# A change to a kernel

A Trainium2 kernel in Tile for eight cores. Each change is traced through the code before it is run; then its result is given, and at the end why.

## The inputs

From the reference program:

~~~python
D_MODEL = 1024
BATCH = 1
SEQ = 512
DEPTH = 1
HEAD_DIM = 64
N_DIFF_HEADS = 4
DIFF_V_DIM = 2 * HEAD_DIM
DIFF_QK_WIDTH = N_DIFF_HEADS * 2 * HEAD_DIM
DIFF_WIDTH = N_DIFF_HEADS * DIFF_V_DIM
N_FOX_HEADS = 8
FOX_WIDTH = N_FOX_HEADS * HEAD_DIM
MIX_WIDTH = DIFF_WIDTH + FOX_WIDTH
IN_PROJ_WIDTH = 2 * DIFF_QK_WIDTH + DIFF_WIDTH + 3 * FOX_WIDTH + N_FOX_HEADS
SPLIT_POINTS = (DIFF_QK_WIDTH, 2 * DIFF_QK_WIDTH, 2 * DIFF_QK_WIDTH + DIFF_WIDTH,
                2 * DIFF_QK_WIDTH + DIFF_WIDTH + FOX_WIDTH,
                2 * DIFF_QK_WIDTH + DIFF_WIDTH + 2 * FOX_WIDTH,
                2 * DIFF_QK_WIDTH + DIFF_WIDTH + 3 * FOX_WIDTH)
Q_BLOCK = 128
N_BUCKETS = 32
MAX_DISTANCE = 128
PEER_HEADS = 8
PEER_QUERY_DIM = 256
PEER_HALF_DIM = PEER_QUERY_DIM // 2
PEER_N_KEYS = 128
PEER_N_EXPERTS = PEER_N_KEYS * PEER_N_KEYS
PEER_TOPK = 16
PEER_CHUNK = 128
EPS = 1e-6
NEG_INF = -1e30
kernel_name = "hymba_diff_fox_peer_block"
def setup_float32(seed: int = 0) -> dict:
    key = jax.random.key(0)
    ks = jax.random.split(key, 24)
    D = D_MODEL
    nrm = lambda k, shape, s: jax.random.normal(k, shape, jnp.float32) * s
    gain = lambda k, shape: 1.0 + nrm(k, shape, 0.02)
    return {
        "x": nrm(ks[0], (BATCH, SEQ, D), 1.0),
        "c": nrm(ks[1], (BATCH, D), 1.0),
        "rel_bias": nrm(ks[2], (N_BUCKETS, N_DIFF_HEADS), 0.5),
        "w_ada": nrm(ks[3], (DEPTH, D, 6 * D), 0.5 * D ** -0.5),
        "b_ada": nrm(ks[4], (DEPTH, 6 * D), 0.02),
        "g_pre_mix": gain(ks[5], (DEPTH, D)),
        "g_post_mix": gain(ks[6], (DEPTH, D)),
        "w_in": nrm(ks[7], (DEPTH, D, IN_PROJ_WIDTH), D ** -0.5),
        "b_f": 1.0 + nrm(ks[8], (DEPTH, N_FOX_HEADS), 0.5),
        "lam_q1": nrm(ks[9], (DEPTH, HEAD_DIM), 0.1),
        "lam_k1": nrm(ks[10], (DEPTH, HEAD_DIM), 0.1),
        "lam_q2": nrm(ks[11], (DEPTH, HEAD_DIM), 0.1),
        "lam_k2": nrm(ks[12], (DEPTH, HEAD_DIM), 0.1),
        "g_subln": gain(ks[13], (DEPTH, DIFF_V_DIM)),
        "w_o": nrm(ks[14], (DEPTH, MIX_WIDTH, D), MIX_WIDTH ** -0.5),
        "g_pre_ffn": gain(ks[15], (DEPTH, D)),
        "g_post_ffn": gain(ks[16], (DEPTH, D)),
        "w_pq": nrm(ks[17], (DEPTH, D, PEER_HEADS * PEER_QUERY_DIM), D ** -0.5),
        "sub_keys": nrm(ks[18], (DEPTH, 2, PEER_N_KEYS, PEER_HALF_DIM), PEER_HALF_DIM ** -0.5),
        "peer_u": nrm(ks[19], (DEPTH, PEER_N_EXPERTS, D), D ** -0.5),
        "peer_v": nrm(ks[20], (DEPTH, PEER_N_EXPERTS, D), D ** -0.5),
    }
def setup_float32(seed=0):
    import zlib
    import numpy as np
    out = dict(_drawn_inputs(seed))
    spreads = {}
    factors = {'lam_q1': 3.218, 'lam_k1': 5.74, 'g_post_ffn': 8.0}
    for name, (base, spread) in spreads.items():
        noise = np.random.default_rng([zlib.crc32(name.encode()), seed]).standard_normal(out[name].shape)
        drawn = base * np.exp(spread * noise) if base else spread * noise
        out[name] = __import__('jax').numpy.asarray(drawn.astype(out[name].dtype))
    for name, factor in factors.items():
        out[name] = (out[name] * factor).astype(out[name].dtype)
    return out
def setup_inputs():
    return {k: jnp.asarray(v).astype(jnp.bfloat16) for k, v in setup_float32(0).items()}
~~~

## The kernel

This version passes the check below. Parts that the changes do not touch are left out, as marked.

~~~python
import math
import numpy as np
import concourse.bass as bass
from concourse import mybir
F32 = mybir.dt.float32
F32R = mybir.dt.float32r
BF = mybir.dt.bfloat16
U32 = mybir.dt.uint32
ALU = mybir.AluOpType
ACTF = mybir.ActivationFunctionType
AX = mybir.AxisListType
CORES = [list(range(8))]
EPS = 1e-6
NEG = -1e30
ALL8 = ("core_a", "core_b", "hbm")
def input_shard_spec():
    return {
        "w_ada": (None, ALL8, None),
        "c": (None, ALL8),
        "peer_u": (None, ALL8, None),
        "peer_v": (None, ALL8, None),
    }
def _bucket(dist):
    d = max(dist, 1)
    if dist < 16:
        return dist
    return min(31, 16 + int(math.log(d / 16.0) / math.log(8.0) * 16 + 1e-9))
def _constants():
    import ml_dtypes
# ... lines 30 to 34 left out
    iota = np.tile(np.arange(128), (128, 1))
    oh = np.zeros((33, 640), np.float32)
    for v in range(640):
        oh[_bucket(511 - v) if v <= 511 else 32, v] = 1.0
    bf = ml_dtypes.bfloat16
    return {
        "identF": ident,
        "blkF": blk,
        "identB": ident.astype(bf),
        "restB": np.concatenate([mask, iota, tri, ones], axis=1).astype(bf),
        "oh": oh.astype(bf),
    }
def kernel(tc, ins, outs):
    nc = tc.nc
    out = outs[0]
    pid = nc.partition_id()
    V, S, G, T, SP = nc.vector, nc.scalar, nc.gpsimd, nc.tensor, nc.sync
    cd = {k: nc.inline_tensor(v, name="const_" + k) for k, v in _constants().items()}
    with (
        tc.sbuf_pool(name="sb", bufs=1) as sb,
        tc.psum_pool(name="ps", bufs=1) as pp,
        tc.tile_pool(name="dr", bufs=1, space=bass.MemoryType.DRAM) as dr,
        tc.manual_schedule(),
    ):
        PSB = {"sp": 2, "tp": 2, "op": 1, "up": 1, "m1": 1, "m2": 1}
        def tile(shape, dt, name, tag="", bufs=None):
            if tag:
                return sb.tile(shape, dt, name=name, tag=tag, bufs=bufs)
            return sb.tile(shape, dt, name=name)
        def bank(name, tag, dt=F32):
            return pp.tile([128, 512 if dt == F32 else 1024], dt, name=name, tag=tag, bufs=PSB[tag])
        def exchange(dst, src, shared, **kw):
            with tc.collective(replica_groups=CORES, shared_outs=shared, sems=1) as cc:
                inc = cc.remote_dma_broadcast_einops(dst, src, remote_sem=cc.sems[0], **kw)
                cc.wait_inc(cc.sems[0], inc, acquire=shared)
        def rstd_of(dst, src, n):
            S.activation(dst, src, ACTF.Ln, bias=epsT[:], scale=1.0 / n)
            S.activation(dst, dst, ACTF.Exp, scale=-0.5)
        S.preload_act_table_set("natural_log_exp_and_others")
        cT = tile([128, 1], BF, "cT")
        SP.dma_start(out=cT[:], in_=ins["c"][0, :].unsqueeze(1))
        wada1 = tile([128, 2048], BF, "wada1", tag="e4")
        SP.dma_start(out=wada1[:], in_=ins["w_ada"][0, :, 0:2048])
        x_sb = tile([128, 4, 1024], BF, "x_sb", tag="x_sb")
        for tt in range(4):
            SP.dma_start(out=x_sb[:, tt, :], in_=ins["x"][0, tt * 128:(tt + 1) * 128, :])
        identTB = tile([128, 128], BF, "identTB")
        SP.dma_start(out=identTB[:], in_=cd["identB"][:, :])
        win = tile([128, 8, 450], BF, "win", tag="win")
        wsrc = ins["w_in"][0].rearrange("(k p) c -> p k c", p=128)
        p64 = pid * 64
        wcols = (
            (0, 1536 + p64, 64),
            (64, p64, 64),
            (128, 2048 + p64, 64),
            (192, 512 + p64, 64),
            (256, 2560 + p64, 64),
            (320, 1024 + (pid // 2) * 128, 128),
            (448, 3072 + pid, 1),
        )
        def load_win(n):
            dst, src, w = wcols[n]
            SP.dma_start(out=win[:, :, dst:dst + w], in_=wsrc[:, :, bass.ds(src, w)])
        ohT = tile([33, 640], BF, "ohT")
        rb = tile([33, 1], BF, "rb")
        vecs = tile([56, 128], BF, "vecs", tag="lj")
        SP.dma_start(out=ohT[:], in_=cd["oh"][:, :])
        SP.dma_start(out=rb[0:32, :], in_=ins["rel_bias"][:, bass.ds(pid // 2, 1)])
        SP.dma_start(out=vecs[0:8, :], in_=ins["g_pre_mix"][0, :].rearrange("(k p) -> k p", p=128))
        SP.dma_start(out=vecs[8:56, :], in_=ins["b_ada"][0, :].rearrange("(k p) -> k p", p=128))
        gate_d = dr.tile([4, 8], BF, name="gate_d")
        def hold(n, ap):
            SP.dma_start(out=gate_d[n:n + 1, :], in_=ap)
        identB, ohB = identTB[:], ohT[:]
        identT = tile([128, 128], F32, "identT")
        G.tensor_copy(identT[:], identB)
        identF = identT[:]
        epsT = tile([128, 1], F32, "epsT")
        V.memset(epsT[:], EPS)
        zrow = tile([1, 256], BF, "zrow")
        V.memset(zrow[:], 0.0)
        eT = tile([128, 32], F32, "eT")
        V.memset(eT[:], math.e)
        nhT = tile([128, 1], F32, "nhT")
        V.memset(nhT[:], -0.5)
        sg = tile([128, 4], F32, "sg")
        V.tensor_scalar(sg[:, 0:1], cT[:], -1.0, 80.0, ALU.mult, ALU.min)
        S.activation(sg[:, 1:2], sg[:, 0:1], ACTF.Exp)
        V.tensor_scalar(sg[:, 1:2], sg[:, 1:2], 1.0, None, ALU.add)
        V.reciprocal(sg[:, 2:3], sg[:, 1:2])
        V.tensor_tensor(sg[:, 3:4], sg[:, 2:3], cT[:], ALU.mult)
        shl = tile([128, 2], BF, "shl")
        V.tensor_copy(shl[:, 0:1], sg[:, 3:4])
        V.tensor_tensor(shl[:, 1:2], sg[:, 3:4], shl[:, 0:1], ALU.subtract)
        ssq = tile([128, 4], F32, "ssq")
        junk = tile([128, 1024], BF, "junk", tag="kT")
        junk2 = tile([128, 1024], BF, "junk2", tag="cumB")
        def stat(tt):
            if tt % 2 == 0:
                S.activation(junk[:], x_sb[:, tt, :], ACTF.Square, accum_out=ssq[:, tt:tt + 1])
            else:
                V.tensor_tensor_reduce(junk2[:], x_sb[:, tt, :], x_sb[:, tt, :], 1.0, 0.0, ALU.mult, ALU.add, ssq[:, tt:tt + 1])
        def mod_part(w, n, name):
            m_ps = bank(name + "ps", "m2")
            for j in range(n):
                T.matmul(m_ps[:, j * 2:j * 2 + 2], lhsT=w[:, j * 128:(j + 1) * 128], rhs=shl[:], start=True, stop=True)
            loc = tile([128, n], F32, name + "l")
            V.tensor_reduce(loc[:], m_ps[:, 0:2 * n].rearrange("p (j t) -> p j t", t=2), AX.X, ALU.add)
            every = tile([128, 8, n], F32, name + "a")
            exchange(every[:], loc[:], [every[:]], repeat="R p f -> S p R f")
            if n == 16:
                hold(3, loc[0:1, 0:4].bitcast(BF))
                for i in range(4):
                    load_win(i)
            return every
        mod1 = mod_part(wada1, 16, "mo1")
        wm_ps = bank("wm_ps", "op")
        for n in range(40):
            T.matmul(wm_ps[:, 0:128], lhsT=x_sb[:, 0, 0:128], rhs=x_sb[:, 0, 128:256], start=True, stop=True)
        for tt in range(3):
            stat(tt)
        ssq2 = tile([128, 2], F32, "ssq2")
        S.activation(junk[:, 0:512], x_sb[:, 3, 0:512], ACTF.Square, accum_out=ssq2[:, 0:1])
        V.tensor_tensor_reduce(
            junk2[:, 0:512], x_sb[:, 3, 512:1024], x_sb[:, 3, 512:1024], 1.0, 0.0, ALU.mult, ALU.add, ssq2[:, 1:2]
        )
        V.tensor_tensor(ssq[:, 3:4], ssq2[:, 0:1], ssq2[:, 1:2], ALU.add)
        rbB = tile([33, 128], BF, "rbB")
        V.memset(rbB[32:33, :], NEG)
        V.tensor_copy(rbB[0:32, :], rb[0:32, :].broadcast_to([32, 128]))
        rv = tile([128, 640], F32, "rv", tag="vS")
        rps = [bank("rp", "up"), bank("rp", "m1")]
        for n, (o, w) in enumerate(((0, 512), (512, 128))):
            T.matmul(rps[n][:, 0:w], lhsT=rbB[:], rhs=ohB[:, o:o + w], start=True, stop=True)
        vT_ps = bank("vT_ps", "m2", BF)
        T.transpose(vT_ps[:, 0:56], vecs[:], identB[0:56, 0:56])
        warm_ps = bank("warm", "op")
        for n in range(16):
            T.matmul(warm_ps[:, 0:128], lhsT=x_sb[:, 0, 0:128], rhs=x_sb[:, 0, 128:256], start=True, stop=True)
        rst = tile([128, 4], F32, "rst")
        rstd_of(rst[:], ssq[:], 1024)
        dg = tile([128, 4, 2, 128], BF, "dg", tag="kT")
        for tt in range(4):
            S.activation(dg[:, tt, 0, :], identB, ACTF.Copy, scale=rst[:, tt:tt + 1])
            V.scalar_tensor_tensor(dg[:, tt, 1, :], identB, rst[:, tt:tt + 1], dg[:, tt, 0, :], ALU.mult, ALU.subtract)
        vT = tile([128, 80], F32, "vT")
        V.tensor_copy(vT[:, 24:80], vT_ps[:, 0:56])
        gpost1, gpre2, gpost2, gpre1 = (vT[:, i * 8:i * 8 + 8] for i in range(4))
        for n, (o, w) in enumerate(((0, 512), (512, 128))):
            V.tensor_copy(rv[:, o:o + w], rps[n][:, 0:w])
        rv_d = dr.tile([128 * 640], F32, name="rv_d")
        SP.dma_start(out=rv_d[:].rearrange("(p w) -> p w", w=640), in_=rv[:])
        for n in range(4, 7):
            load_win(n)
        bfc = tile([128, 1], BF, "bfc")
        SP.dma_start(out=bfc[:], in_=ins["b_f"][0:1, bass.ds(pid, 1)].broadcast_to([128, 1]))
        hT = tile([128, 8, 512], F32R, "hT", tag="t16a")
        xtags = ("sp", "tp", "m2", "sp", "tp", "m1")
        xps = {}
        def xmat(k):
            xp = bank("xp", xtags[k % 6])
            xps[k] = xp
            for tt in range(4):
                for z in range(2):
                    T.matmul(
                        xp[:, tt * 128:(tt + 1) * 128],
                        lhsT=x_sb[:, tt, k * 128:(k + 1) * 128],
                        rhs=dg[:, tt, z, :],
                        start=z == 0,
                        stop=z == 1,
                    )
        def xevac(k):
            xp = xps[k]
            if k % 2 == 0:
                S.activation(hT[:, k, :], xp[:], ACTF.Identity, bias=sh1[:, k:k + 1], scale=a1[:, k:k + 1])
            else:
                V.tensor_scalar(hT[:, k, :], xp[:], a1[:, k:k + 1], sh1[:, k:k + 1], ALU.mult, ALU.add)
        for k in range(6):
            xmat(k)
        mod = tile([128, 48], F32, "mod")
        V.tensor_reduce(mod[:, 0:16], mod1[:].rearrange("p r j -> p j r"), AX.X, ALU.add)
        V.tensor_tensor(mod[:, 0:16], mod[:, 0:16], vT[:, 32:48], ALU.add)
        sh1, sc1, gt1, sh2, sc2, gt2 = (mod[:, i * 8:i * 8 + 8] for i in range(6))
        mv = tile([128, 4, 8], F32, "mv")
# ... lines 219 to 224 left out
        UT = tile([128, 8, 2048], BF, "UT")
        us = [tile([128, 4, 1024], BF, f"us{i}", tag=f"wq{i}") for i in range(4)]
        wpq = []
        def load_u(e):
            SP.dma_start(out=us[e // 4][:, e % 4, :], in_=ins["peer_u"][0, e * 128:(e + 1) * 128, :])
        ups = {}
        def flip(es, tags, w=0):
            for e, tag in zip(es, tags):
                up = bank("up", tag, BF)
                ups[e] = up
                for _ in range(w):
                    T.transpose(up[:, 0:128], identB, identB)
                for k in range(8):
                    T.transpose(up[:, k * 128:(k + 1) * 128], us[e // 4][:, e % 4, k * 128:(k + 1) * 128], identB)
        def unflip(es, engs):
            for e, eng in zip(es, engs):
                dst = UT[:, :, e * 128:(e + 1) * 128]
                src = ups[e][:].rearrange("p (k c) -> p k c", k=8)
                if eng == 0:
                    V.tensor_copy(dst, src)
                else:
                    S.activation(dst, src, ACTF.Copy)
        def load_wpq(i):
            wpq.append(tile([128, 2, 2048], BF, f"wpq{i}", tag=f"wq{i}"))
            for k in range(2):
                SP.dma_start(out=wpq[i][:, k, :], in_=ins["w_pq"][0, (i * 2 + k) * 128:(i * 2 + k + 1) * 128, :])
        Tz = tile([128, 512], F32, "Tz", tag="Tz")
        SP.dma_start(out=Tz[:], in_=rv_d[127:127 + 128 * 639].rearrange("(p w) -> p w", w=639)[:, 0:512])
        load_u(0)
        load_u(1)
        blkT = tile([128, 128], F32, "blkT")
        SP.dma_start(out=blkT[:], in_=cd["blkF"][:, :])
        restB = tile([128, 512], BF, "restB")
        SP.dma_start(out=restB[:], in_=cd["restB"][:, :])
        blkF = blkT[:]
        i2 = tile([128, 128, 16], BF, "i2", tag="e4")
        maskB, iotaB, triB, onesB = (restB[:, i * 128:(i + 1) * 128] for i in range(4))
        G.tensor_copy(i2[:], iotaB.unsqueeze(2).broadcast_to([128, 128, 16]))
        for e in range(2, 12):
            load_u(e)
        wada2 = tile([128, 4096], BF, "wada2", tag="h2a")
        for hf in range(2):
            SP.dma_start(
                out=wada2[:, hf * 2048:(hf + 1) * 2048], in_=ins["w_ada"][0, :, 2048 + hf * 2048:4096 + hf * 2048]
            )
        wod = tile([128, 4, 1024], BF, "wod", tag="x_sb")
        wof = tile([128, 8, 1024], BF, "wof", tag="wof")
        for h in range(4):
            SP.dma_start(out=wod[:, h, :], in_=ins["w_o"][0, h * 128:(h + 1) * 128, :])
        wof_q = [(f, hf) for f in range(0, 8, 2) for hf in range(2)]
        def load_wof():
            f, hf = wof_q.pop(0)
            SP.dma_start(
                out=wof[hf * 64:(hf + 1) * 64, f:f + 2, :],
                in_=ins["w_o"][0, 512 + f * 64:640 + f * 64, :].rearrange("(k p) c -> p k c", p=64),
            )
        lams = tile([128, 4, 64], BF, "lams")
        gsub = tile([128, 1], BF, "gsub")
        vecs2 = tile([24, 128], BF, "vecs2")
        xo = tile([64, 1024], BF, "xo")
        skr = tile([128, 2, 128], BF, "skr")
        for n, k in enumerate(("lam_q1", "lam_k1", "lam_q2", "lam_k2")):
            SP.dma_start(out=lams[:, n, :], in_=ins[k][0:1, :].broadcast_to([128, 64]))
            load_wof()
        SP.dma_start(out=gsub[:], in_=ins["g_subln"][0, :].unsqueeze(1))
        for n, k in enumerate(("g_post_mix", "g_pre_ffn", "g_post_ffn")):
            SP.dma_start(out=vecs2[n * 8:(n + 1) * 8, :], in_=ins[k][0, :].rearrange("(k p) -> k p", p=128))
            load_wof()
        for g in range(2):
            SP.dma_start(out=xo[g * 32:(g + 1) * 32, :], in_=ins["x"][0, bass.ds(g * 256 + pid * 32, 32), :])
        load_wof()
        SP.dma_start(out=skr[:], in_=ins["sub_keys"][0].rearrange("a n d -> n a d"))
        for k in range(8):
            xevac(k)
# ... lines 299 to 303 left out
        zf = tile([128, 8, 4], F32, "zf")
        for n, (dst, sc) in enumerate(((qT, 0.125), (kT, 1.0))):
            pj = bank("pj", "sp")
            for k in range(8):
# ... lines 308 to 311 left out
        def att_q(qt, kind):
            n = (qt + 1) * 128
            qs = slice(qt * 128, n)
            pb = slice(64, 128) if kind == 0 else slice(0, 64)
            sp = bank("sp", "sp")
            T.matmul(sp[:, 0:n], lhsT=qT[pb, qs], rhs=kT[pb, 0:n], start=True, stop=kind == 0)
            if kind == 1:
                T.matmul(sp[:, qs], lhsT=identB, rhs=maskB, start=False, stop=True)
            unit[qt, kind] = sp
# ... lines 321 to 333 left out
        def att_z(qt, kind):
            n = (qt + 1) * 128
            mx, pr = unit[qt, kind]
            V.reciprocal(mx[:, 3:4], mx[:, 2:3])
            dz = tile([128, 128], F32R, "dz", tag="dz", bufs=2)
            V.tensor_scalar(dz[:], identB, mx[:, 3:4], None, ALU.mult)
            unit[qt, kind] = [mx, pr, dz]
# ... lines 341 to 350 left out
        def att_c(qt, kind):
            n = (qt + 1) * 128
            tp, pt = unit[qt, kind]
            if kind == 0:
                V.tensor_copy(pt[:, 0:n], tp[:, 0:n])
            else:
                S.activation(pt[:, 0:n], tp[:, 0:n], ACTF.Copy)
        def att_v(qt, kind):
            tp, pt = unit[qt, kind]
            op = bank("op", "op")
            vo = 128 if kind == 0 else 0
            for kb in range(qt + 1):
                T.matmul(op[:, 0:128], lhsT=vS[:, kb, vo:vo + 128], rhs=pt[:, kb * 128:(kb + 1) * 128], start=kb == 0, stop=kb == qt)
            d0 = (qt % 2) * 4
            S.activation(
                os_[qt // 2][:, d0:d0 + 4, kind, :], op[:, 0:128].rearrange("p (a b) -> p a b", a=4), ACTF.Copy
            )
        h2a = tile([128, 2, 8, 8, 32], BF, "h2a", tag="h2a")
        x1 = tile([128, 8, 64], F32, "x1")
        def b8(v):
            return v.unsqueeze(2).broadcast_to([128, 8, 32])
        def bt(v):
            return v.unsqueeze(1).broadcast_to([128, 8, 32])
        def ssq8(src, name):
            sq = tile([128, 32, 8], F32, name, tag="sq8")
            S.activation(sq[:].rearrange("p t k -> p k t"), src, ACTF.Square)
            sr_ = tile([128, 32], F32R, name + "s", tag="s8", bufs=2)
            with nc.allow_low_precision("sums accumulate in float32"):
                V.tensor_reduce(sr_[:], sq[:], AX.X, ALU.add)
            p = bank(name + "p", "m1")
            T.matmul(p[:, 0:32], lhsT=onesR[:], rhs=sr_[:], start=True, stop=True)
            return p
        def rs8(p, name):
            r = tile([128, 32], F32, name + "r", tag="r8", bufs=2)
            rstd_of(r[:], p[:, 0:32], 1024)
            return r
        st = [dict(), dict()]
        def swap(g):
            orx = tile([128, 8, 2, 32], F32, "orx", tag="orx", bufs=2)
            st[g]["orx"] = orx
            exchange(
                orx[:].rearrange("p s k t -> p s (k t)"),
                os_[g][:].rearrange("p s k t -> p s (k t)"),
                [orx[:]],
                rearrange="R p S f -> S p R f",
            )
        def seg1a(g):
            orx = st[g]["orx"]
            odc = tile([128, 4, 32], F32, "odc", tag="odc", bufs=2)
            ov = orx[:].rearrange("p (h m) k t -> p h m k t", m=2)
            V.scalar_tensor_tensor(odc[:], ov[:, :, 1, 0, :], nlam[:], ov[:, :, 0, 0, :], ALU.mult, ALU.add)
            fhl = tile([128, 8, 32], BF, "fhl", tag="fhl", bufs=2)
            S.activation(fhl[:], orx[:, :, 1, :], ACTF.Copy)
            osq = tile([128, 128], F32R, "osq", tag="osq")
            S.activation(osq[:], odc[:].rearrange("p h t -> p (h t)"), ACTF.Square)
            V.tensor_tensor(fhl[64:128], orx[64:128, :, 1, :], fhl[64:128], ALU.subtract)
            oq_ps = bank("oq_ps", "up" if g == 0 else "op")
            T.matmul(oq_ps[:, 0:128], lhsT=onesR[:], rhs=osq[:], start=True, stop=True)
            st[g]["f"], st[g]["o"] = fhl, (odc, oq_ps)
        def seg1b(g):
            odc, oq_ps = st[g]["o"]
            ors = tile([128, 4, 32], F32, "ors", tag="ors")
            rstd_of(ors[:].rearrange("p h t -> p (h t)"), oq_ps[:, 0:128], 128)
            odn = tile([128, 4, 32], F32, "odn", tag="odn")
            V.scalar_tensor_tensor(odn[:], odc[:], g08[:], ors[:], ALU.mult, ALU.mult)
            dhl = tile([128, 2, 4, 32], BF, "dhl", tag="dhl", bufs=2)
            V.tensor_copy(dhl[:, 0], odn[:])
            V.tensor_tensor(dhl[:, 1], odn[:], dhl[:, 0], ALU.subtract)
            st[g]["d"] = dhl
        def seg2f(g):
            fhl = st[g]["f"]
            y_ps = bank("y_ps", "m2")
            st[g]["y"] = y_ps
            T.matmul(y_ps[:, 0:256], lhsT=zrow[:, 0:128], rhs=zrow[:], start=True, stop=False)
            for k in range(8):
                o = y_ps[:, k * 32:(k + 1) * 32]
                ks = slice(k * 128, (k + 1) * 128)
                for f in range(8):
                    T.matmul(o, lhsT=wof[:, f, ks], rhs=fhl[:, f, :], start=False, stop=False)
        def seg2d(g):
            dhl, y_ps = st[g]["d"], st[g]["y"]
            for k in range(8):
                o = y_ps[:, k * 32:(k + 1) * 32]
                ks = slice(k * 128, (k + 1) * 128)
                for h in range(4):
                    for z in range(2):
                        last = k == 7 and h == 3 and z == 1
                        T.matmul(o, lhsT=wod[:, h, ks], rhs=dhl[:, z, h, :], start=False, stop=last)
            st[g]["yv"] = y_ps[:, 0:256].rearrange("p (k t) -> p k t", k=8)
        def seg2b(g):
            yv = st[g]["yv"]
            st[g]["yp"] = ssq8(yv, "ysq")
            yt = tile([128, 8, 32], F32, "yt", tag="yt", bufs=2)
            V.tensor_tensor(yt[:], yv, b8(gg1), ALU.mult)
            st[g]["yt"] = yt
        def seg3a(g):
            yt = st[g]["yt"]
            yr = rs8(st[g]["yp"], "ysq")
            x1g = x1[:, :, g * 32:(g + 1) * 32]
            V.tensor_tensor(yt[:], yt[:], bt(yr[:]), ALU.mult)
            V.tensor_tensor(x1g, yt[:], xoT[:, :, g * 32:(g + 1) * 32], ALU.add)
            st[g]["xp"] = ssq8(x1g, "xsq")
            V.tensor_tensor(yt[:], x1g, b8(a2), ALU.mult)
        def seg4(g):
            h2 = st[g]["yt"]
            xr = rs8(st[g]["xp"], "xsq")
            V.tensor_tensor(h2[:], h2[:], bt(xr[:]), ALU.mult)
            hhl = tile([128, 2, 8, 32], BF, "hhl", tag="hhl", bufs=2)
            V.tensor_tensor(hhl[:, 0], h2[:], b8(sh2), ALU.add)
            exchange(
                h2a[:, g].rearrange("p r k t -> p r (k t)"),
                hhl[:, 0].rearrange("p k t -> p (k t)"),
                [h2a[:, g]],
                repeat="R p f -> S p R f",
            )
            V.tensor_tensor(h2[:], h2[:], b8(sh2), ALU.add)
            V.tensor_tensor(hhl[:, 1], h2[:], hhl[:, 0], ALU.subtract)
            st[g]["hhl"] = hhl
        def queries(g, b):
            hhl = st[g]["hhl"]
            if b == 0:
                st[g]["qhl"] = tile([128, 2, 16, 32], BF, "qhl", tag="qT" if g == 0 else "odc2")
            qhl = st[g]["qhl"]
            if True:
                qp = bank("qp", "up" if b == 0 else "m1")
                for m in range(8):
                    hp = b * 8 + m
# ... lines 478 to 489 left out
        def scores(g):
            qhl = st[g]["qhl"]
            sc_ps = bank("sc_ps", "tp")
            for h in range(8):
                hg, hh = divmod(h, 2)
                for p in range(2):
                    i = hh * 2 + p
                    for z in range(2):
                        T.matmul(
                            sc_ps[hg * 32:(hg + 1) * 32, i * 128:(i + 1) * 128],
                            lhsT=qhl[:, z, h * 2 + p, :],
                            rhs=skT[:, p, :],
                            start=z == 0,
                            stop=z == 1,
                            tile_position=(0, hg * 32),
                        )
            return sc_ps
        def route_a(sc_ps):
            sv = tile([128, 2, 2, 16], F32, "sv", tag="sv")
            si = tile([128, 2, 2, 16], U32, "si", tag="si")
            for hh in range(2):
                a = [sv[:, hh, p, 0:8] for p in range(2)]
                b = [sv[:, hh, p, 8:16] for p in range(2)]
                src = [sc_ps[:, (hh * 2 + p) * 128:(hh * 2 + p + 1) * 128] for p in range(2)]
                tmp = [tile([128, 128], F32, "tk", tag="tk", bufs=2) for p in range(2)]
                for p in range(2):
                    V.max(a[p], src[p])
                for p in range(2):
                    V.match_replace(tmp[p][:], a[p], src[p], NEG)
                for p in range(2):
                    V.max_index(si[:, hh, p, 0:8], a[p], src[p])
                for p in range(2):
                    V.max(b[p], tmp[p][:])
                for p in range(2):
                    V.max_index(si[:, hh, p, 8:16], b[p], tmp[p][:])
            sr = tile([128, 2, 2, 16, 16], BF, "sr", tag="sbf", bufs=2)
            for p in range(2):
                S.activation(sr[:, p], si[:, :, p, :].unsqueeze(3).broadcast_to([128, 2, 16, 16]), ACTF.Copy)
            return sv, si, sr
        def route_b(args):
            sv, si, sr = args
            cand = tile([128, 2, 112], F32, "cand", tag="cand")
            V.memset(cand[:, :, 64:112].rearrange("p h (b a) -> p h b a", b=3)[:, :, :, 0:4], NEG)
            V.tensor_tensor(
                cand[:, :, 0:64].rearrange("p h (a b) -> p h a b", a=4),
                sv[:, :, 0, 0:4].unsqueeze(3).broadcast_to([128, 2, 4, 16]),
                sv[:, :, 1, :].unsqueeze(2).broadcast_to([128, 2, 4, 16]),
                ALU.add,
            )
            V.tensor_tensor(
                cand[:, :, 64:112].rearrange("p h (b a) -> p h b a", b=3)[:, :, :, 4:16],
                sv[:, :, 0, 4:16].unsqueeze(2).broadcast_to([128, 2, 3, 12]),
                sv[:, :, 1, 0:3].unsqueeze(3).broadcast_to([128, 2, 3, 12]),
                ALU.add,
            )
            tv = tile([128, 2, 16], F32, "tv", tag="tv")
            pos = tile([128, 2, 16], U32, "pos", tag="pos")
            a = [tv[:, hh, 0:8] for hh in range(2)]
            b = [tv[:, hh, 8:16] for hh in range(2)]
            src = [cand[:, hh, :] for hh in range(2)]
            tmp = [tile([128, 128], F32, "tk", tag="tk", bufs=2)[:, 0:112] for hh in range(2)]
            for hh in range(2):
                V.max(a[hh], src[hh])
# ... lines 553 to 556 left out
            gx = tile([128, 2, 16], F32, "gx", tag="gx")
            V.tensor_tensor(gx[:], tv[:], tv[:, :, 0:1].broadcast_to([128, 2, 16]), ALU.subtract)
            G.tensor_tensor(gx[:].rearrange("p h k -> p (h k)"), eT[:], gx[:].rearrange("p h k -> p (h k)"), ALU.pow)
            for hh in range(2):
# ... lines 561 to 578 left out
            V.tensor_tensor(
                eq[:],
                ab[:].rearrange("q p (h k) -> q (p h) k", h=2).unsqueeze(2).broadcast_to([128, 4, 16, 16]),
                i2[:, 0:16, :].unsqueeze(1).broadcast_to([128, 4, 16, 16]),
                ALU.is_equal,
            )
            V.tensor_tensor(eq[:], eq[:], sr[:].rearrange("q p h c k -> q (p h) c k"), ALU.mult)
            with nc.allow_low_precision("small integers are exact in bf16"):
                for w in (8, 4, 2):
# ... lines 588 to 590 left out
                )
            return X3, gx, gz
        def turn(g, X3, js):
            x3_ps = bank("x3_ps", "op")
            for hg in range(4):
                r = slice(hg * 32, (hg + 1) * 32)
                for j in js:
                    T.matmul(
                        x3_ps[r, j * 32:(j + 1) * 32],
                        lhsT=X3[r, j, :],
                        rhs=identB[r, r],
                        start=True,
                        stop=True,
                        tile_position=(hg * 32, hg * 32),
                    )
            lo, hi = js[0] * 32, js[-1] * 32 + 32
            V.tensor_copy(xts[g][:].rearrange("p a t -> p (a t)")[:, lo:hi], x3_ps[:, lo:hi])
        xts = [tile([128, 3, 32], BF, "xt", tag="xt", bufs=2) for _ in range(2)]
        def route_c(g, args):
            turn(g, args[0], (0, 1))
        def route_g(g, args):
            X3, gx, gz = args
            V.tensor_reduce(gz[:, 0, :], gx[:], AX.X, ALU.add)
            V.reciprocal(gz[:, 1, :], gz[:, 0, :])
            V.tensor_tensor(
                X3[:, 2, :].rearrange("p (h k) -> p h k", h=2),
                gx[:],
                gz[:, 1, :].unsqueeze(2).broadcast_to([128, 2, 16]),
                ALU.mult,
            )
        Aall = tile([128, 2, 16, 8, 32], BF, "Aall", tag="t16a")
        aps = {}
        def expm(g, e2, mid=None):
            ap_ = bank("ap_", "sp")
            aps[g, e2] = ap_
            for j in range(2):
                e = e2 * 2 + j
                for k in range(8):
                    T.matmul(
                        ap_[:, j * 256:(j + 1) * 256].rearrange("p (r t) -> p r t", r=8),
                        lhsT=UT[:, k, e * 128:(e + 1) * 128],
                        rhs=h2a[:, g, :, k, :],
                        start=k == 0,
                        stop=k == 7,
                    )
                if mid and j == 0:
                    mid()
        def expe(g, e2):
            S.activation(
                Aall[:, g, e2 * 2:e2 * 2 + 2].rearrange("p e r t -> p (e r t)"), aps[g, e2][:], ACTF.Gelu_apprx_tanh
            )
        def experts(g, lo, hi):
            for e2 in range(lo, hi):
                expm(g, e2)
                expe(g, e2)
        QPt = tile([128, 4, 128, 16], BF, "QPt", tag="wof")
        GG = tile([128, 4, 8, 16, 16], BF, "GG", tag="t16b")
        def hot(p):
            xt = xts[p // 2]
            ts = slice((p % 2) * 16, (p % 2) * 16 + 16)
            for n in range(2):
                V.tensor_tensor(
                    QPt[:, (p % 2) * 2 + n], i2[:], xt[:, 1 - n, ts].unsqueeze(1).broadcast_to([128, 128, 16]), ALU.is_equal
                )
        def gmul(p):
            ts = slice((p % 2) * 16, (p % 2) * 16 + 16)
            P = QPt[:, (p % 2) * 2 + 1]
            V.tensor_tensor(P, P, xts[p // 2][:, 2, ts].unsqueeze(1).broadcast_to([128, 128, 16]), ALU.mult)
        def gates(p):
            xt = xts[p // 2]
            ts = slice((p % 2) * 16, (p % 2) * 16 + 16)
            Q, P = QPt[:, (p % 2) * 2], QPt[:, (p % 2) * 2 + 1]
            Gs, Gr = GG[:, p % 2], GG[:, 2 + p % 2]
            for t4 in range(4):
                gps = bank("gps", ("up", "op", "m1", "m2")[t4])
                for j in range(4):
                    t = t4 * 4 + j
                    T.matmul(gps[:, j * 128:(j + 1) * 128], lhsT=Q[:, :, t], rhs=P[:, :, t], start=True, stop=True)
                S.activation(
                    Gs[:, :, :, t4 * 4:t4 * 4 + 4].rearrange("p d i t -> p t (d i)"),
                    gps[:].rearrange("p (t c) -> p t c", t=4),
                    ACTF.Copy,
                )
            exchange(
                Gr.rearrange("p s i t -> p s (i t)"),
                Gs.rearrange("p s i t -> p s (i t)"),
                [Gr],
                rearrange="R p S f -> S p R f",
            )
        vv = []
        def load_v():
            for i in range(4):
                vv.append(tile([128, 4, 1024], BF, f"vv{i}", tag=f"wq{3 - i}"))
                for e in range(4):
                    SP.dma_start(out=vv[i][:, e, :], in_=ins["peer_v"][0, (i * 4 + e) * 128:(i * 4 + e + 1) * 128, :])
        Wt = tile([128, 2, 16, 8, 16], BF, "Wt", tag="x_sb")
        oall = tile([128, 4, 8, 128], BF, "oall", tag="win")
        def outv(p):
            half = out[0, (p // 2) * 256:(p // 2 + 1) * 256, :].rearrange("t d -> (t d)")
            return half.rearrange("(R pp q d) -> pp q R d", R=8, pp=2, q=128)[p % 2]
        x1r = tile([128, 4, 128], F32, "x1r", tag="cumB")
        ggr = tile([128, 128], F32, "ggr")
        def rows():
            tx = [tile([128, 2, 16, 8], F32, "tx", tag="yt", bufs=2) for t in range(2)]
            tg = tile([128, 16, 8], F32, "tg", tag="odn")
            for p in range(4):
                G.tensor_copy(tx[p // 2][:, p % 2], x1[:, :, p * 16:(p + 1) * 16].rearrange("p k t -> p t k"))
            G.tensor_copy(tg[:], gg2.unsqueeze(1).broadcast_to([128, 16, 8]))
            return tx, tg
        def rowt(tx, tg):
            xp1 = bank("xp1", "op")
            for p in range(4):
                T.transpose(xp1[:, p * 128:(p + 1) * 128], tx[p // 2][:, p % 2].rearrange("p t k -> p (t k)"), identF)
            S.activation(x1r[:].rearrange("p a d -> p (a d)"), xp1[:], ACTF.Copy)
            gp1 = bank("gp1", "m2")
            T.transpose(gp1[:, 0:128], tg[:].rearrange("p t k -> p (t k)"), identF)
            S.activation(ggr[:], gp1[:, 0:128], ACTF.Copy)
        def weigh(p, eng=V):
            ts = slice((p % 2) * 16, (p % 2) * 16 + 16)
            eng.tensor_tensor(
                Wt[:, p % 2], GG[:, 2 + p % 2].rearrange("p s i t -> p i s t"), Aall[:, p // 2, :, :, ts], ALU.mult
            )
        def values(p, hf, Y, mid=None, at=9):
            yp = bank("yp", "tp")
            for e in range(16):
                T.matmul(
                    yp[:],
                    lhsT=Wt[:, p % 2, e].rearrange("p s t -> p (s t)"),
                    rhs=vv[e // 4][:, e % 4, hf * 512:(hf + 1) * 512],
                    start=e == 0,
                    stop=e == 15,
                )
                if mid and e == at:
                    mid()
            S.activation(Y[:, hf * 512:(hf + 1) * 512], yp[:], ACTF.Copy)
        def reduce(p, Y):
            y2 = tile([128, 128], BF, "y2", tag="y2", bufs=2)
            with tc.collective(replica_groups=CORES, shared_outs=[y2[:]], shared_ins=[Y[:]], sems=1) as cc:
                inc = cc.remote_dma_broadcast_einops(
                    y2[:],
                    Y[:],
                    remote_sem=cc.sems[0],
                    reduce="R (S t) (q d) -> S (t q) d",
                    sizes={"q": 8},
                    op=ALU.add,
                )
                cc.wait_inc(cc.sems[0], inc, acquire=[y2[:]], acquire_for_writing=[Y[:]])
            return y2
        def finish(p, y2):
            fz = tile([128, 4], F32, "fz", tag="fz", bufs=2)
            jk = tile([128, 128], F32, "jk", tag="tk", bufs=2)
            S.activation(jk[:], y2[:], ACTF.Square, accum_out=fz[:, 0:1])
            f_ps = bank("f_ps", "m1")
            T.matmul(f_ps[:, 0:1], lhsT=blkF, rhs=fz[:, 0:1], start=True, stop=True)
            V.tensor_scalar(fz[:, 2:3], f_ps[:, 0:1], 1.0 / 1024, EPS, ALU.mult, ALU.add)
            G.tensor_tensor(fz[:, 1:2], fz[:, 2:3], nhT[:], ALU.pow)
            V.scalar_tensor_tensor(jk[:], y2[:], fz[:, 1:2], ggr[:], ALU.mult, ALU.mult)
            ob = tile([128, 128], BF, "ob", tag="ob", bufs=2)
            V.tensor_tensor(ob[:], jk[:], x1r[:, p, :], ALU.add)
            exchange(oall[:, p], ob[:], [oall[:, p]], repeat="R p f -> S p R f")
            SP.dma_start(out=outv(p), in_=oall[:, p])
        D, F = 0, 1
        units = [(0, D), (1, D), (2, D), (0, F), (1, F), (3, D), (2, F), (3, F)]
        def att_p(tt):
            pv = bank("pv", ("tp", "tp", "m2", "op")[tt])
            for k in range(8):
                T.matmul(pv[:, 0:194], lhsT=hT[:, k, tt * 128:(tt + 1) * 128], rhs=wR[:, k, 256:450], start=k == 0, stop=k == 7)
            V.tensor_scalar(zf[:, 0, tt:tt + 1], pv[:, 192:193], bfc[:], None, ALU.add)
            S.activation(
                vS[:, tt, 0:128].rearrange("p (a b) -> p a b", a=2),
                pv[:, 0:64].unsqueeze(1).broadcast_to([128, 2, 64]),
                ACTF.Copy,
            )
            V.tensor_copy(vS[:, tt, 128:256], pv[:, 64:192])
# ... lines 765 to 778 left out
        att_m(*units[2])
        flip((0, 1), ("up", "m1"), 4)
        att_z(*units[1])
        att_t(*units[1])
# ... lines 783 to 792 left out
        V.tensor_tensor(lhl[:, 1], lfe[:], lhl[:, 0], ALU.subtract)
        cm_ps = bank("cm_ps", "m2")
        T.matmul(cm_ps[:], lhsT=zrow[:, 0:128], rhs=zrow[:, 0:128].unsqueeze(1).broadcast_to([1, 4, 128]), start=True, stop=False)
        for i in range(4):
            o = cm_ps[:, i * 128:(i + 1) * 128]
            for z in range(2):
                if i:
                    T.matmul(o, lhsT=lhl[:, z, 4 + i:5 + i].broadcast_to([128, 128]), rhs=onesB, start=False, stop=False)
                T.matmul(o, lhsT=lhl[:, z, i:i + 1].broadcast_to([128, 128]), rhs=triB, start=False, stop=i == 3 and z == 1)
        cumB = tile([128, 512], F32, "cumB", tag="cumB")
        S.activation(cumB[:], cm_ps[:], ACTF.Copy)
        unflip((0,), (0,))
        att_v(*units[0])
        for u in range(3, 10):
            if u < 7:
                att_q(*units[u + 1])
            pair = (2 * u - 4, 2 * u - 3)
            if u < 8:
                flip(pair, ("up", "m1"), 2 if u < 4 else 1)
            if u < 8:
                att_m(*units[u])
            if u < 9:
                att_z(*units[u - 1])
                att_t(*units[u - 1])
            att_c(*units[u - 2])
            if u < 8:
                unflip(pair, (0, 1))
            if u == 9:
                seg1a(0)
            att_v(*units[u - 2])
            if u == 5:
                lsum = tile([128, 2], F32, "lsum")
                lj = tile([128, 64], F32, "lj", tag="lj")
                for n in range(2):
                    V.tensor_tensor_reduce(lj[:], lams[:, 2 * n, :], lams[:, 2 * n + 1, :], 1.0, 0.0, ALU.mult, ALU.add, lsum[:, n:n + 1])
                S.activation(lsum[:], lsum[:], ACTF.Exp)
                nlam = tile([128, 1], F32, "nlam")
                lam0 = 0.8 - 0.6 * math.exp(-0.3 * 0)
                V.tensor_tensor(nlam[:], lsum[:, 1:2], lsum[:, 0:1], ALU.subtract)
                V.tensor_scalar(nlam[:], nlam[:], -lam0, None, ALU.add)
                g08 = tile([128, 1], F32, "g08")
                V.tensor_scalar(g08[:], gsub[:], 1.0 - lam0, None, ALU.mult)
                onesR = tile([128, 128], F32R, "onesR")
                V.tensor_copy(onesR[:], onesB)
            if u == 6:
                swap(0)
            if u == 8:
                mod2 = mod_part(wada2, 32, "mo2")
                hold(2, st[0]["orx"][0:1, 0, 0, 0:4].bitcast(BF))
                for e in range(12, 16):
                    load_u(e)
                xoT = tile([128, 8, 64], F32, "xoT")
                xo_ps = bank("xo_ps", "m1")
                for k in range(8):
                    T.matmul(xo_ps[:, k * 64:(k + 1) * 64], lhsT=xo[:, k * 128:(k + 1) * 128], rhs=identB[0:64, 0:64], start=True, stop=True)
                V.tensor_copy(xoT[:].rearrange("p k t -> p (k t)"), xo_ps[:])
                skT = tile([128, 2, 128], BF, "skT")
                sk_ps = bank("sk_ps", "m2", BF)
                for a in range(2):
                    T.transpose(sk_ps[:, a * 128:(a + 1) * 128], skr[:, a, :], identB)
                T.transpose(sk_ps[:, 256:280], vecs2[:], identB[0:24, 0:24])
                V.tensor_copy(vT[:, 0:24], sk_ps[:, 256:280])
                V.tensor_copy(skT[:].rearrange("p a n -> p (a n)"), sk_ps[:, 0:256])
        swap(1)
        seg1b(0)
        seg2f(0)
        seg2d(0)
        V.tensor_reduce(mod[:, 16:48], mod2[:].rearrange("p r j -> p j r"), AX.X, ALU.add)
        V.tensor_tensor(mod[:, 16:48], mod[:, 16:48], vT[:, 48:80], ALU.add)
        V.tensor_tensor(gg1, gt1, gpost1, ALU.mult)
        V.scalar_tensor_tensor(a2, sc2, 1.0, gpre2, ALU.add, ALU.mult)
        V.tensor_tensor(gg2, gt2, gpost2, ALU.mult)
        hold(0, st[1]["orx"][0:1, 0, 0, 0:4].bitcast(BF))
        load_wpq(0)
        load_wpq(1)
        seg1a(1)
        seg2b(0)
        seg1b(1)
        seg2f(1)
        seg3a(0)
        seg2d(1)
        seg4(0)
        hold(1, h2a[0:1, 0, 0, 0, 0:8])
        load_wpq(2)
        flip((12, 13), ("up", "op"))
        flip((14, 15), ("tp", "tp"))
        load_wpq(3)
        seg2b(1)
        expm(0, 0)
        seg3a(1)
        expm(0, 1)
        seg4(1)
        expe(0, 0)
        expe(0, 1)
        unflip((12, 13), (0, 1))
        unflip((14, 15), (0, 0))
        experts(0, 2, 4)
        queries(0, 0)
        queries(0, 1)
        queries(1, 0)
        sc0 = scores(0)
        queries(1, 1)
        tx = rows()
        load_v()
        experts(0, 4, 5)
        sc1 = scores(1)
        rowt(*tx)
        r0 = route_a(sc0)
        r0 = route_b(r0)
        experts(0, 5, 8)
        experts(1, 0, 1)
        expm(1, 1, lambda: route_c(0, r0))
        expe(1, 1)
        route_g(0, r0)
        hot(0)
        expm(1, 2, lambda: turn(0, r0[0], (2,)))
        expe(1, 2)
        gmul(0)
        expm(1, 3)
        expe(1, 3)
        gates(0)
        hot(1)
        gmul(1)
        experts(1, 4, 5)
        r1 = route_a(sc1)
        expm(1, 5, lambda: gates(1))
        expe(1, 5)
        weigh(0)
        r1 = route_b(r1)
        experts(1, 6, 8)
        y2s = {}
        def vstage(p):
            Y = tile([128, 1024], BF, "Y", tag="kT" if p % 2 == 0 else "Tz")
            fin = (lambda: finish(p - 1, y2s[p - 1])) if p else None
            if p == 0:
                values(0, 0, Y, lambda: route_c(1, r1), 7)
                route_g(1, r1)
                hot(2)
                values(0, 1, Y, lambda: turn(1, r1[0], (2,)), 5)
                gmul(2)
                weigh(1)
                gates(2)
                hot(3)
                gmul(3)
            else:
                values(p, 0, Y, (lambda: gates(3)) if p == 1 else None)
                weigh(p + 1) if p < 3 else None
                values(p, 1, Y, lambda: finish(p - 1, y2s[p - 1]))
            y2s[p] = reduce(p, Y)
        for p in range(4):
            vstage(p)
        finish(3, y2s[3])
~~~

## The check

Each version is built for the chip and then run in the instruction-level simulator with its race detector on. The run must end, and the outputs must be finite and agree with the reference within bounds. A version can fail by a data race, a semaphore race, a deadlock, NaN or inf, wrong values, a read of memory that it has not written, or a refusal by the build. The simulator fills memory that was never written with NaN and refuses most reads of bytes that still belong to an earlier tile. Tile gives a tile its slot at its first write; tiles of one tag take their slots in the order in which the code first writes them, while other ready work may be reordered; a deadlock over slots is found when the kernel is built.

## Change 1, to the kernel above

~~~diff
--- before.py
+++ after.py
@@ -817,10 +817,10 @@
             att_c(*units[u - 2])
             if u < 8:
                 unflip(pair, (0, 1))
-            if u == 9:
-                seg1a(0)
             att_v(*units[u - 2])
-            if u == 5:
+            if u == 6:
+                swap(0)
+            if u == 7:
                 lsum = tile([128, 2], F32, "lsum")
                 lj = tile([128, 64], F32, "lj", tag="lj")
                 for n in range(2):
@@ -834,28 +834,27 @@
                 V.tensor_scalar(g08[:], gsub[:], 1.0 - lam0, None, ALU.mult)
                 onesR = tile([128, 128], F32R, "onesR")
                 V.tensor_copy(onesR[:], onesB)
-            if u == 6:
-                swap(0)
             if u == 8:
                 mod2 = mod_part(wada2, 32, "mo2")
                 hold(2, st[0]["orx"][0:1, 0, 0, 0:4].bitcast(BF))
                 for e in range(12, 16):
                     load_u(e)
-                xoT = tile([128, 8, 64], F32, "xoT")
-                xo_ps = bank("xo_ps", "m1")
-                for k in range(8):
-                    T.matmul(xo_ps[:, k * 64:(k + 1) * 64], lhsT=xo[:, k * 128:(k + 1) * 128], rhs=identB[0:64, 0:64], start=True, stop=True)
-                V.tensor_copy(xoT[:].rearrange("p k t -> p (k t)"), xo_ps[:])
-                skT = tile([128, 2, 128], BF, "skT")
-                sk_ps = bank("sk_ps", "m2", BF)
-                for a in range(2):
-                    T.transpose(sk_ps[:, a * 128:(a + 1) * 128], skr[:, a, :], identB)
-                T.transpose(sk_ps[:, 256:280], vecs2[:], identB[0:24, 0:24])
-                V.tensor_copy(vT[:, 0:24], sk_ps[:, 256:280])
-                V.tensor_copy(skT[:].rearrange("p a n -> p (a n)"), sk_ps[:, 0:256])
         swap(1)
+        seg1a(0)
         seg1b(0)
         seg2f(0)
+        xoT = tile([128, 8, 64], F32, "xoT")
+        xo_ps = bank("xo_ps", "m1")
+        for k in range(8):
+            T.matmul(xo_ps[:, k * 64:(k + 1) * 64], lhsT=xo[:, k * 128:(k + 1) * 128], rhs=identB[0:64, 0:64], start=True, stop=True)
+        V.tensor_copy(xoT[:].rearrange("p k t -> p (k t)"), xo_ps[:])
+        skT = tile([128, 2, 128], BF, "skT")
+        sk_ps = bank("sk_ps", "m2", BF)
+        for a in range(2):
+            T.transpose(sk_ps[:, a * 128:(a + 1) * 128], skr[:, a, :], identB)
+        T.transpose(sk_ps[:, 256:280], vecs2[:], identB[0:24, 0:24])
+        V.tensor_copy(vT[:, 0:24], sk_ps[:, 256:280])
+        V.tensor_copy(skT[:].rearrange("p a n -> p (a n)"), sk_ps[:, 0:256])
         seg2d(0)
         V.tensor_reduce(mod[:, 16:48], mod2[:].rearrange("p r j -> p j r"), AX.X, ALU.add)
         V.tensor_tensor(mod[:, 16:48], mod[:, 16:48], vT[:, 48:80], ALU.add)
~~~

### Trace

1. The diff, hunk by hunk.
 - Hunk 1a: `seg1a(0)` leaves `u == 9`, where it stood between `att_c` and `att_v`. It touches `orx`, `odc`, `fhl`, `osq`, bank tag "up", `nlam` and `onesR`.
 - Hunk 1b: `swap(0)` at `u == 6` is now written before the lambda block. The lambda block (`lsum`, `lj`, `nlam`, `g08`, `onesR`) moves from `u == 5` to `u == 7`.
 - Hunk 2a: the `u == 8` block keeps `mod2`, `hold(2, ...)` and `load_u(12..15)`. It loses `xoT`/`xo_ps` (tag "m1") and `skT`/`sk_ps` (tag "m2"), including the copy into `vT[:, 0:24]`.
 - Hunk 2b: after `swap(1)` the order is `seg1a(0)`, `seg1b(0)`, `seg2f(0)`, then the `xoT` and `skT` blocks, then `seg2d(0)`.
 No shape or index changes, and no SBUF tile is added.

2. Hunk 1b, `swap(0)`. Does `os_[0]` hold all its data at `u == 6`? `att_v` writes `os_[qt // 2]`, so `os_[0]` takes query tiles 0 and 1 of both kinds: units 0, 1, 3 and 4. `att_v(*units[0])` runs before the loop. `att_v(*units[u - 2])` runs units 1, 2, 3, 4 at u = 3, 4, 5, 6. At u = 6 `att_v(*units[4])` is written above `if u == 6: swap(0)`. Nothing else in that trip stands between the old and the new place, since the `u == 5` and `u == 8` blocks are skipped. Closed.

3. Hunk 1b, the lambda block at `u == 7`. Its outputs are `nlam` (read in `seg1a`), `g08` (read in `seg1b`) and `onesR` (read in `seg1a` and `ssq8`). The first of these reads in the printed code is now `seg1a(0)` after the loop, so u = 7 precedes it. Its inputs `lams`, `gsub` and `onesB` come from DMAs issued well before. `lj` follows `vecs` in tag "lj", and `vecs` is last read by `T.transpose(vT_ps[:, 0:56], vecs[:], ...)`, long before. Python binds `nlam` and the others before use. Closed.

4. Hunk 1a, `seg1a(0)` after `swap(1)`. It reads `st[0]["orx"]`, written by `swap(0)` and acquired through `cc.wait_inc(..., acquire=shared)`. Tag "orx" has `bufs=2`, so `swap(1)` takes the other slot. Bank "up": the last earlier "up" tile is the first of the pair in `flip` at u = 7, that is pair (10, 11). `unflip(pair, (0, 1))` evacuates it in the same trip. `oq_ps` then takes the slot and is read in `seg1b(0)` by `rstd_of(..., oq_ps[:, 0:128], 128)`. Nothing asks for "up" between the two. Closed.

5. Hunk 2b, the `xoT` block, bank "m1". Before it, "m1" was last used by the second tile of pair (10, 11) at u = 7, evacuated by `unflip`. In the old place `xo_ps` followed that same tile. Its reader `V.tensor_copy(xoT..., xo_ps[:])` needs nothing from later code. The next "m1" tile is `ssq8`'s `p` in `seg2b(0)`. `xoT` is first read in `seg3a(0)`, later still. Closed.

6. Hunk 2b, the `skT` block, bank "m2". `PSB = {... "m2": 1}` gives this tag one slot. The first writes in tag "m2", in code order from u = 8 to `seg2f(1)`, are now:
 - `mod_part(wada2, 32, "mo2")`: `m_ps`, read once by `V.tensor_reduce(loc[:], m_ps...)`;
 - `seg2f(0)`: `y_ps = bank("y_ps", "m2")`, first written by `T.matmul(y_ps[:, 0:256], lhsT=zrow[:, 0:128], rhs=zrow[:], start=True, stop=False)`;
 - the block: `sk_ps = bank("sk_ps", "m2", BF)`, first written by `T.transpose(sk_ps[:, a * 128:(a + 1) * 128], skr[:, a, :], identB)`;
 - `seg2f(1)`: a second `y_ps`.
 Before the change `sk_ps` came ahead of `y_ps`: it was written and copied out inside `u == 8`.
 Question: can `sk_ps` get the slot while `y_ps` of g = 0 is still live?

7. Who uses `y_ps` of g = 0 after `seg2f(0)`? Three places:
 - `seg2d(0)`: 8 × 4 × 2 = 64 matmuls with `start=False`, the last with `stop=last`;
 - `seg2b(0)`: `ssq8(yv, "ysq")`, whose `S.activation(..., src, ACTF.Square)` reads the bank;
 - `seg2b(0)`: `V.tensor_tensor(yt[:], yv, b8(gg1), ALU.mult)` reads it again.
 All three are written below the `sk_ps` block. The slot is therefore freed only after the `yt` multiply of `seg2b(0)`.

8. In code order on the TensorE stream, the transpose into `sk_ps` precedes the 64 matmuls of `seg2d(0)`. The transpose waits for the slot, the slot waits for `seg2b(0)`, and that waits for `seg2d(0)`, which sits behind the transpose. The Trainium skill states that matmuls start and complete in program order, and a transpose is a matmul with transpose mode on, so the engine cannot step around it once that order is emitted.
 Question: could a scheduler hoist `seg2d(0)` and `seg2b(0)` above the transpose and so break the cycle?

9. Test by data alone. `seg2d(0)` needs `dhl` (from `seg1b(0)`), `wod` and `y_ps`, and none of these depends on `sk_ps`, so by data alone it could be hoisted. The multiply in `seg2b(0)` also reads `gg1`. `gg1` is written by `V.tensor_tensor(gg1, gt1, gpost1, ALU.mult)`. From `gpost1, gpre2, gpost2, gpre1 = (vT[:, i * 8:i * 8 + 8] for i in range(4))`, `gpost1` is `vT[:, 0:8]`. The printed writer of those columns is `V.tensor_copy(vT[:, 0:24], sk_ps[:, 256:280])`, in the moved block; the earlier `vT[:, 24:80]` copy does not cover them. That copy reads `sk_ps`, filled by `T.transpose(sk_ps[:, 256:280], vecs2[:], identB[0:24, 0:24])`.
 The chain is: `sk_ps` needs the "m2" slot → `y_ps` must be released → the `yt` multiply must finish → `gg1` → `gpost1` → the copy out of `sk_ps` → `sk_ps`. It closes on true data dependencies, so no legal reordering opens it.

10. Could `sk_ps` be first written before `y_ps`, as the older code had it? Tiles of one tag are first written in the order in which the code writes them, and `seg2f(0)` now writes `y_ps` first. A half-bank share is not available either: each `bank` call asks for `[128, 512]` F32 or `[128, 1024]` BF, both 2 KiB, a whole bank. The tag counts sum to 2+2+1+1+1+1 = 8, all the banks a partition has, so no spare exists.

11. Remaining places. `skT` is read only from `scores(0)` on, later. `mod2` is still made at u = 8, before its reduce into `mod[:, 16:48]`. `hold(2, ...)` reads `st[0]["orx"]`, set at u = 6. `hold(0, st[1]["orx"]...)` follows `swap(1)`. The columns `vT[:, 48:80]` come from the early `vT_ps` copy. The bodies of `att_m` and `att_t` are left out, and the finding does not rest on them.

12. Weighing. Steps 2 to 5 and 11 leave no fault. Steps 6 to 10 give one that holds on every schedule: two tiles share the single "m2" slot, the later one must be read before the earlier one can be released, and the code writes the earlier one first. Nothing wrong can be computed before this, because a deadlock over slots is found when the kernel is built. The forecast is a deadlock over PSUM slots, found when the kernel is built.

Verdict before the run: it deadlocks (chance of passing: 2 in 100).

### Result

The version deadlocked.

~~~text
concourse.bass_interp.DeadlockException: Deadlock detected!
Tile sk_ps_1019 (needed by I-1020, InstMatmult from kernel.py::854) is waiting for a slot of tag 'm2' of pool 'ps' (bufs=1); all of that tag's slots are held by y_ps_941.
If the tiles on a line above must be live at the same time, raise bufs= for their tag or give some of them another tag.
Core 0, ins I-1021, InstMatmult from kernel.py::854 deadlocked waiting for instruction I-1020, InstMatmult from kernel.py::854 to start in instruction I-1021
Core 0, ins I-1022, InstMatmult from kernel.py::855 deadlocked waiting for instruction I-1020, InstMatmult from kernel.py::854 to start in instruction I-1022
Core 0, ins I-1022, InstMatmult from kernel.py::855 deadlocked waiting for instruction I-1021, InstMatmult from kernel.py::854 to start in instruction I-1022
Core 0, ins I-1023, InstTensorCopy from kernel.py::856 deadlocked waiting for instruction I-1022, InstMatmult from kernel.py::855 to complete in instruction I-1023
Core 0, ins I-1023, InstTensorCopy from kernel.py::856 deadlocked waiting for instruction I-1021, InstMatmult from kernel.py::854 to complete in instruction I-1023
Core 0, ins I-1023, InstTensorCopy from kernel.py::856 deadlocked waiting for instruction I-1020, InstMatmult from kernel.py::854 to complete in instruction I-1023
Core 0, ins I-1024, InstTensorCopy from kernel.py::857 deadlocked waiting for instruction I-1021, InstMatmult from kernel.py::854 to complete in instruction I-1024
Core 0, ins I-1024, InstTensorCopy from kernel.py::857 deadlocked waiting for instruction I-1020, InstMatmult from kernel.py::854 to complete in instruction I-1024
Core 0, ins I-1024, InstTensorCopy from kernel.py::857 deadlocked waiting for instruction I-1023, InstTensorCopy from kernel.py::856 to start in instruction I-1024
Core 0, ins I-1025, InstMatmult from kernel.py::438 deadlocked waiting for instruction I-102
~~~

## Trying a fix

Steps 6 to 9 found this fault: the message's `sk_ps_1019`, needed by I-1020, waits for the only "m2" slot, held by `y_ps_941`. The repair must give `sk_ps` a bank freed above it. "up" qualifies, since `seg1b(0)` has already read `oq_ps`.

~~~diff
--- before.py
+++ after.py
@@ -850,5 +850,5 @@
         V.tensor_copy(xoT[:].rearrange("p k t -> p (k t)"), xo_ps[:])
         skT = tile([128, 2, 128], BF, "skT")
-        sk_ps = bank("sk_ps", "m2", BF)
+        sk_ps = bank("sk_ps", "up", BF)
         for a in range(2):
             T.transpose(sk_ps[:, a * 128:(a + 1) * 128], skr[:, a, :], identB)
~~~

In "up" the order is now `oq_ps`, `sk_ps`, then the first tile of `flip((12, 13), ...)`. Each one's readers stand above the next one's first write, and `y_ps` can stay live through `seg2b(0)`. The total stays at 8 banks, and the transposes no longer share a bank with the open sums. The remaining risk is a second fault, such as a race around the moved collective readers, that the build stopped short of showing; none is visible in the printed lines. Chance of passing: 92 in 100.

The patched version passed the check.

The pass confirms that "up" has room for `sk_ps` here and that no second fault stood behind the first for this check; the patched version was not run on a chip. The patch cures the fault and keeps the whole change. Its price is that the transposes wait for the `Ln` of `seg1b(0)` to read `oq_ps`. By the printed order tag "op" is another place. The try's "must" is too strong: with "m2" kept, the `skT` block could also stand above `seg2f(0)`, so that both copies out of `sk_ps` come before the first write of `y_ps`. The latter was not run. The forecast's "no longer share a bank" is false: `sk_ps` never got the bank of `y_ps`.

## Why change 1 failed

The deciding rule is that tiles of one tag are first written in code order, and `PSB` gives "m2" one slot. A tile there must be releasable without anything that a later tile of the tag produces. Before the change the transposes stood in the `u == 8` block, ahead of `seg2f(0)`, and both copies out of `sk_ps` were written before the first write of `y_ps`.

On a chip. The build stops while the instructions are being ordered, so no program exists and nothing reaches a chip.

The trace in hindsight. Steps 6 to 9 decided it and hold: the order of first writes in "m2", then the readers of `y_ps`, then the path through `gg1`. The message bears out the slot conflict. The path through `gg1` is not shown by it and rests on the printed lines; step 9 names only the printed writer of `gpost1`. Steps 4 and 5 take it that `att_t`, whose body is left out, uses neither "up" nor "m1". The patched version passed with those places unchanged, which agrees with them but does not test them one by one.

To carry over. When a block that uses a one-slot PSUM tag moves below the first write of another tile of that tag, list every later use of the earlier tile. Check that none of them needs data that the moved block produces, or must wait in its engine's order behind an instruction of the block that waits for the slot.
